# A change to a kernel

A Trainium2 kernel in raw Bass for eight cores. Each change is traced through the code before it is run; then its result is given, and at the end why.

## The inputs

From the reference program:

~~~python
D_MODEL = 1024
BATCH = 1
SEQ = 512
DEPTH = 1
N_META = 16
MLA_HEADS = 8
QK_NOPE_DIM = 128
QK_ROPE_DIM = 64
V_HEAD_DIM = 128
Q_LORA_RANK = 384
KV_LORA_RANK = 256
ROPE_THETA = 10000.0
Q_BLOCK = 128
SOFTMAX_SCALE = (QK_NOPE_DIM + QK_ROPE_DIM) ** -0.5
D_ATTN = MLA_HEADS * V_HEAD_DIM
SSM_HEADS = 16
SSM_HEAD_DIM = 64
SSM_GROUPS = 2
HEADS_PER_GROUP = SSM_HEADS // SSM_GROUPS
SSM_STATE = 128
SSM_CONV = 4
CHUNK = 128
D_SSM = SSM_HEADS * SSM_HEAD_DIM
D_XBC = D_SSM + 2 * SSM_GROUPS * SSM_STATE
D_MIX = D_ATTN + D_SSM
D_FF = 2816
FFN_CONV = 3
EPS = 1e-6
IN_SPLITS = (Q_LORA_RANK, KV_LORA_RANK, QK_ROPE_DIM, D_SSM, D_XBC, SSM_HEADS)
D_IN = sum(IN_SPLITS)
kernel_name = 'hymba_mla_ssd_convffn_layer'
_drawn_inputs = setup_inputs
def setup_inputs(seed: int = 0) -> dict:
    key = jax.random.key(seed)
    ks = jax.random.split(key, 26)
    f32 = jnp.float32
    def nrm(k, shape, scale):
        return scale * jax.random.normal(k, shape, f32)
    def gain(k, n):
        return 1.0 + 0.05 * jax.random.normal(k, (DEPTH, n), f32)
    dt0 = jnp.exp(jax.random.uniform(ks[17], (DEPTH, SSM_HEADS), f32, math.log(1e-3), math.log(1e-1)))
    return {
        'x': nrm(ks[0], (BATCH, SEQ, D_MODEL), 1.0),
        'meta_tokens': nrm(ks[1], (N_META, D_MODEL), 1.0),
        'norm_mix_pre': gain(ks[2], D_MODEL),
        'norm_mix_post': gain(ks[3], D_MODEL),
        'norm_ffn_pre': gain(ks[4], D_MODEL),
        'norm_ffn_post': gain(ks[5], D_MODEL),
        'w_in': nrm(ks[6], (DEPTH, D_MODEL, D_IN), D_MODEL ** -0.5),
        'q_a_norm': gain(ks[7], Q_LORA_RANK),
        'w_uq': nrm(ks[8], (DEPTH, Q_LORA_RANK, MLA_HEADS, QK_NOPE_DIM + QK_ROPE_DIM), Q_LORA_RANK ** -0.5),
        'kv_a_norm': gain(ks[9], KV_LORA_RANK),
        'w_ukv': nrm(ks[10], (DEPTH, KV_LORA_RANK, MLA_HEADS, QK_NOPE_DIM + V_HEAD_DIM), KV_LORA_RANK ** -0.5),
        'attn_out_norm': gain(ks[11], D_ATTN),
        'ssm_conv_w': nrm(ks[12], (DEPTH, SSM_CONV, D_XBC), SSM_CONV ** -0.5),
        'ssm_conv_b': nrm(ks[13], (DEPTH, D_XBC), 0.02),
        'ssm_dt_bias': dt0 + jnp.log(-jnp.expm1(-dt0)),
        'ssm_A_log': jnp.log(jax.random.uniform(ks[14], (DEPTH, SSM_HEADS), f32, 1.0, 16.0)),
        'ssm_D': 1.0 + 0.1 * jax.random.normal(ks[15], (DEPTH, SSM_HEADS), f32),
        'ssm_norm': gain(ks[16], D_SSM),
        'w_out': nrm(ks[18], (DEPTH, D_MIX, D_MODEL), D_MIX ** -0.5),
        'w_up': nrm(ks[19], (DEPTH, D_MODEL, 2 * D_FF), D_MODEL ** -0.5),
        'ffn_conv_w': nrm(ks[20], (DEPTH, FFN_CONV, 2 * D_FF), FFN_CONV ** -0.5),
        'ffn_conv_b': nrm(ks[21], (DEPTH, 2 * D_FF), 0.02),
        'w_down': nrm(ks[22], (DEPTH, D_FF, D_MODEL), D_FF ** -0.5),
    }
def setup_inputs(seed=0):
    import zlib
    import numpy as np
    out = dict(_drawn_inputs(seed))
    spreads = {}
    factors = {'ssm_conv_b': 3.247, 'ffn_conv_b': 3.312}
    for name, (base, spread) in spreads.items():
        noise = np.random.default_rng([zlib.crc32(name.encode()), seed]).standard_normal(out[name].shape)
        drawn = base * np.exp(spread * noise) if base else spread * noise
        out[name] = __import__('jax').numpy.asarray(drawn.astype(out[name].dtype))
    for name, factor in factors.items():
        out[name] = (out[name] * factor).astype(out[name].dtype)
    return out
~~~

## The kernel

This version passes the check below. Parts that the changes do not touch are left out, as marked.

~~~python
from contextlib import ExitStack
import concourse.bass as bass
import numpy as np
from concourse import mybir
F32 = mybir.dt.float32
F32R = mybir.dt.float32r
BF16 = mybir.dt.bfloat16
ALU = mybir.AluOpType
ACT = mybir.ActivationFunctionType
AX = mybir.AxisListType
P = 128
BANK = 512
CORES = 8
D, SEQ, META = 1024, 512, 16
TOK = META + SEQ
OWN = SEQ // CORES
HALO = 2
WIN = OWN + HALO
W0 = TOK - WIN
HALF = TOK // 2
KD = D // P
HEADS, NOPE, ROPE, DV = 8, 128, 64, 128
R_Q, R_KV = 384, 256
KQ, KKV = R_Q // P, R_KV // P
SCALE = float(NOPE + ROPE) ** -0.5
SH, SP, GROUPS, STATE, TAPS = 16, 64, 2, 128, 4
D_SSM = SH * SP
XT = D_SSM // P
HG = SH // GROUPS
GC = HG * SP
CT = XT + 2 * GROUPS
PAST = 4
KEYT = PAST + 1
D_FF, FTAPS = 2816, 3
KF = D_FF // P
CF = 2 * KF
UPC = KF // 2
ROWS = HEADS * WIN
RT = 5
RW = 106
CWIN = 70
EPS = 1e-6
NEG = -1e30
V_PRE = 0
V_QA = V_PRE + KD
V_KVA = V_QA + KQ
V_ATT = V_KVA + KKV
V_SN = V_ATT + HEADS
V_FF = V_SN + XT
V_CW = V_FF + KD
V_CB = V_CW + TAPS * CT
V_FW = V_CB + CT
V_FB = V_FW + FTAPS * CF
V_DTB = V_FB + CF
V_AL = V_DTB + 1
V_VALID = V_AL + 1
NV = V_VALID + PAST
STREAM = (
# ... lines 59 to 67 left out
    + [(f"xs{m}", D, True) for m in range(XT)]
    + [(f"out{k}", D, True) for k in range(2 * KD)]
    + [(f"up{i}", D, True) for i in range(4 * UPC)]
    + [(f"dn{j}", D, True) for j in range(KF)]
)
AT = {name: i for i, (name, _, _) in enumerate(STREAM)}
SPLITS = [name for name, _, split in STREAM if split]
SPLIT_AT = {name: j for j, name in enumerate(SPLITS)}
SLOTS = 9
PARTS = 7
EXTRA = 8
MORE = 5
FFN = AT["up0"]
POOL_ACT = 8
X2_BANKS = (6, 7, 0, 1)
PIECES = ((0, 0, 512), (1, 512, 768), (5, 768, 1024))
POOL_UPPER = ("up5", "up7")
LAST = 4
LEAD = 4
def slot_at(i):
    if i < FFN:
        return i % SLOTS
    if i < FFN + EXTRA:
        return SLOTS + i - FFN
    turn = (i - FFN - EXTRA) % (SLOTS + EXTRA)
    return (FFN + turn) % SLOTS if turn < SLOTS else turn
def part_at(j):
    first = SPLIT_AT["up0"]
    if j < first:
        return j % PARTS
    turn = (j - first) % (PARTS + MORE)
    return PARTS + turn if turn < MORE else (first + turn - MORE) % PARTS
def before(place, i):
    return [b for b in range(i) if place(b) == place(i)]
def on_pool(j):
    name = SPLITS[j]
    if name.startswith("dn"):
        i = j - SPLIT_AT["dn0"]
        return i in (0, 1, 2, 5, 7, 8, 10, 11, 12, 15, 19)
    if name.startswith("up"):
        return int(name[2:]) % 2 == 1
    return name.startswith("xs") or (j > SPLIT_AT["z0"] and (j % 3 == 2 if name[0] in "zo" else j % 2 == 1))
def ffn_plan(c, i):
    return SPLIT_AT["up0"] + 4 * c + PARTS + min(c, 4) + i
def ahead(last, lead):
    last = min(last, len(SPLITS) - 1)
    return max(j for j in range(len(SPLITS)) if j <= last or AT[SPLITS[j]] <= AT[SPLITS[last]] + lead)
def upper_count(j):
    return sum(SPLITS[i] not in POOL_UPPER for i in range(j + 1))
def lower_count(j):
    return sum(on_pool(i) == on_pool(j) for i in range(j + 1))
def layer(nc, x_t, x_win, weights, vectors, skip, gains, cos, sin, rope_win, score_mask, y_t):
    with ExitStack() as ctx:
        def sem(name):
            return ctx.enter_context(nc.semaphore(name))
        top = [(nc.sbuf_base + 63) // 64 * 64]
        def size(shape, dt):
            n = 4 if dt != BF16 else 2
            for s in shape[1:]:
                n *= s
            return n
        def fixed(name, shape, dt=F32):
            t = nc.alloc_sbuf_tensor_at(name, shape, dt, offset=top[0])
            top[0] += (size(shape, dt) + 63) // 64 * 64
            return t
        TB = 4 * TOK
# ... lines 134 to 139 left out
        after = fixed("after", [P, P])
# ... lines 141 to 175 left out
        POOL = 28
        def at(name, shape, off, dt=F32):
            assert off * TB + size(shape, dt) <= POOL * TB, name
            return nc.alloc_sbuf_tensor_at(name, shape, dt, offset=pool0 + int(off * TB))
# ... lines 180 to 226 left out
        ssm_t = at("ssm_t", [P, XT, WIN], 5)
        ssm_hi = at("ssm_hi", [P, XT, WIN], 6, F32R)
        ssm_lo = at("ssm_lo", [P, XT, WIN], 7, F32R)
        gain_b = at("gain_post_and_last", [WIN, 2, D], 8)
        off = [o_x]
        def late(name, shape, dt=F32):
            t = nc.alloc_sbuf_tensor_at(name, shape, dt, offset=off[0])
            off[0] += (size(shape, dt) + 63) // 64 * 64
            assert off[0] <= o_x_end
            return t
        act2 = late("act_parts", [P, KF, 2 * OWN], F32R)
        x2t = late("x2_t", [P, KD, WIN])
        x2hi = late("x2_hi", [P, KD, WIN], F32R)
        x2lo = late("x2_lo", [P, KD, WIN], F32R)
# ... lines 241 to 243 left out
        cv = [late(f"ffn_conv_{i}", [P, 4, OWN]) for i in range(2)]
        mix_n = at("mix_n", [WIN, D], 0)
        junk = at("junk", [WIN, D], 2)
        th = [at(f"ffn_tanh_{i}", [P, 2, OWN], 4 + i / 2) for i in range(2)]
        act_f = [at(f"act_{i}", [P, 2, OWN], 5 + i / 2) for i in range(2)]
        y_sum = at("y_sum", [OWN, D], 6)
        fold = at("fold", [OWN, D], 0)
        y_out = at("y_out", [OWN, D], 4)
        ring0 = top[0]
        assert ring0 + SLOTS * 4 * D <= nc.sbuf_usable_end, (ring0, nc.sbuf_usable_end)
# ... lines 254 to 261 left out
        ps = ctx.enter_context(nc.psum_tensor("ps", [P, 8, BANK], F32))
        s_x = [sem(f"x_landed_{k}") for k in range(KD)]
        s_vec, s_tab, s_xw, s_gain, s_h1_own, s_out = (
            sem(n) for n in ("vectors_landed", "tables_landed", "x_window_landed", "gains_landed", "h1_own_landed",
                             "out_written"))
        s_land = [sem(f"block_landed_{i}") for i in range(SLOTS + EXTRA)]
        s_used = sem("block_multiplied")
# ... lines 269 to 306 left out
        s_ydiag, s_yo, s_yg, s_yn, s_yt, s_ytc, s_shi, s_slo = (
            sem(n) for n in ("y_diag", "y_off_scaled", "y_gated", "y_normed", "y_turned",
                             "ssm_t", "ssm_hi", "ssm_lo"))
        s_mix, s_mixsq, s_mixb, s_down, s_ysq2, s_yb = (
            sem(n) for n in ("mix_half_done", "mix_squared", "mix_bias", "down_piece_done", "y_piece_squared", "y_bias"))
        s_rpost, s_h1, s_rff, s_h1t, s_x2, s_x2hi, s_x2lo = (
            sem(n) for n in ("rstd_post", "h1_ready", "rstd_ffn", "h1_turned", "x2_t", "x2_hi",
                             "x2_lo"))
        s_uc, s_ut, s_fconv, s_fth, s_actf, s_acthi, s_actlo = (
            sem(n) for n in ("u_copied", "u_turned", "ffn_conv", "ffn_tanh", "act_ready", "act_hi", "act_lo"))
        s_vtap = sem("value_tap")
        s_fold, s_ysum, s_rlast, s_y = (
            sem(n) for n in ("fold_copied", "y_summed", "rstd_last", "y_out_ready"))
        def slot_of(name):
            return slot_at(AT[name]), len(before(slot_at, AT[name]))
        def landed(name):
            slot, n = slot_of(name)
            return s_land[slot], 16 * (n + 1)
        def used(name):
            return s_used, AT[name] + 1
        def block_of(name):
            return ring[slot_of(name)[0]][:, 0:STREAM[AT[name]][1]]
        def lower_of(name):
            return wlo[slot_of(name)[0]][:, 0:STREAM[AT[name]][1]]
        def pair(b, r=P, w=HALF):
            return ps[0:r, 2 * b:2 * b + 2, 0:w]
        def two(ap):
            return ap.rearrange("p (a b) -> p a b", a=2)
        def rows(r):
            return min(RW, ROWS - RW * r)
        def key_rows(t):
            return P if t < PAST else TOK - PAST * P
        WHOLE = ((0, HALF), (HALF, TOK))
        TILES = [("kd", 80, WHOLE), ("kv0", P, WHOLE), ("kv1", P, WHOLE), ("B0", P, WHOLE), ("B1", P, WHOLE),
                 ("C0", P, ((TOK - CWIN, TOK),)), ("C1", P, ((TOK - CWIN, TOK),))] + \
                [(f"xs{m}", P, WHOLE) for m in range(XT)]
        TILE = {name: n for n, (name, _, _) in enumerate(TILES)}
        CONVS = ["B0", "B1", "C0", "C1"] + [f"xs{m}" for m in range(XT)]
        CONV_CH = {"B0": XT, "B1": XT + 1, "C0": XT + 2, "C1": XT + 3} | {f"xs{m}": m for m in range(XT)}
        ST_SSQ, ST_RQ, ST_NM, ST_DEN, ST_RDEN, ST_Y, ST_TAIL, ST_LAST, ST_OSQ, ST_EPS = 0, 2, 4, 10, 16, 22, 30, 40, 50, 60
        eps = stat[:, ST_EPS:ST_EPS + 1]
        def col(c, n=P):
            return stat[0:n, c:c + 1]
        block = ctx.enter_context(nc.Block())
        @block.sync
        def _(sp):
            def load(i):
                name, n, _ = STREAM[i]
                slot = slot_at(i)
                if before(slot_at, i):
                    sp.wait_ge(s_used, before(slot_at, i)[-1] + 1)
                sp.dma_start(ring[slot][:, 0:n], weights[name]).then_inc(s_land[slot], 16)
            sp.dma_start(vec[:, :], vectors).then_inc(s_vec, 16)
            sp.dma_start(x32[:, 0, :], x_t[:, 0, :]).then_inc(s_x[0], 16)
            load(0)
            for k in range(1, KD):
                sp.dma_start(x32[:, k, :], x_t[:, k, :]).then_inc(s_x[k], 16)
            load(1)
            sp.dma_start(mask32[:, :], score_mask).then_inc(s_tab, 16)
            sp.dma_start(cos_t[:, :], cos).then_inc(s_tab, 16)
            sp.dma_start(sin_t[:, :], sin).then_inc(s_tab, 16)
            sp.dma_start(rope_q[:, :, :], rope_win).then_inc(s_tab, 16)
            sp.dma_start(skip_b[:, :], skip.broadcast_to([WIN, SH])).then_inc(s_tab, 16)
            for i in range(2, AT["xs0"]):
                load(i)
            sp.dma_start(xw[:, :], x_win).then_inc(s_xw, 16)
            for i in range(AT["xs0"], AT["out2"]):
                load(i)
            sp.wait_ge(s_alo, 1)
            for e in (0, 1, 5, 6):
                load(AT[f"up{e}"])
            for i in range(AT["out2"], AT["out4"]):
                load(i)
            sp.wait_ge(s_M, 1)
            load(AT["up2"])
            for i in range(AT["out4"], AT["out8"]):
                load(i)
            sp.wait_ge(s_alo, 1)
            sp.dma_start(gain_b[:, :, :], gains.unsqueeze(0).broadcast_to([WIN, 2, D])).then_inc(s_gain, 16)
            for i in range(AT["out8"], AT["up0"]):
                load(i)
            sp.wait_ge(s_ydiag, GROUPS)
            load(AT["up4"])
            load(AT["up7"])
            sp.wait_ge(s_yn, GROUPS)
            load(AT["up3"])
            for i in range(AT["up8"], len(STREAM)):
                load(i)
            for p, (_, c0, c1) in enumerate(PIECES):
                sp.wait_ge(s_y, p + 1)
                sp.dma_start(y_t[:, c0:c1], y_out[:, c0:c1]).then_inc(s_out, 16)
            sp.wait_ge(s_out, 16 * len(PIECES))
        @block.gpsimd
        def _(pool):
            n = [0]
            def step(ins):
                ins.then_inc(s_pool, 1)
                n[0] += 1
            def done():
                pool.wait_ge(s_pool, n[0])
            made = [0]
            def lower_upto(last, lead=LEAD):
                while made[0] <= ahead(last, lead):
                    j = made[0]
                    made[0] += 1
                    if on_pool(j):
                        w = STREAM[AT[SPLITS[j]]][1]
                        if SPLITS[j] in POOL_UPPER:
                            pool.wait_ge(*landed(SPLITS[j]))
                            pool.wait_ge(s_used, AT[SPLITS[before(part_at, j)[-1]]] + 1)
                            pool.tensor_copy(whi[part_at(j)][:, 0:w], block_of(SPLITS[j])).then_inc(s_hip, 1)
                            pool.wait_ge(s_hip, POOL_UPPER.index(SPLITS[j]) + 1)
                        else:
                            pool.wait_ge(s_hi, upper_count(j))
                        pool.tensor_tensor(lower_of(SPLITS[j]), block_of(SPLITS[j]),
                                           whi[part_at(j)][:, 0:w].bitcast(F32), ALU.subtract).then_inc(s_lop, 1)
# ... lines 423 to 456 left out
            def over_l(ap):
                return ap.unsqueeze(2).broadcast_to([WIN, SH, WIN])
            def over_h(ap):
                return ap.unsqueeze(1).broadcast_to([WIN, SH, WIN])
# ... lines 461 to 469 left out
            pool.wait_ge(s_kvturn, 1)
            pool.tensor_tensor(kv_lo[:, :, :], kv_t[:, :, :], kv_hi[:, :, :].bitcast(F32), ALU.subtract).then_inc(s_kvlo, 1)
            pool.wait_ge(s_decx, 1)
            pool.tensor_tensor(dec[:, :, :], dec[:, :, :], over_l(smt[0:WIN, PAST, 0:SH]), ALU.mult)\
# ... lines 474 to 481 left out
            pool.wait_ge(s_skipd, 1)
            pool.wait_ge(s_decm, 1)
            pool.tensor_tensor(dec[:, :, :], dec[:, :, :], skip_d[:, :, :], ALU.add).then_inc(s_M, 1)
            for b in range(POOL_ACT):
                lower_upto(ffn_plan(b + 2, 2), 0)
                pool.wait_ge(s_acthi, b + 1)
                pool.tensor_tensor(act2[:, 2 * b:2 * b + 2, OWN:], act_f[b % 2][:, :, :],
                                   act2[:, 2 * b:2 * b + 2, 0:OWN].bitcast(F32), ALU.subtract).then_inc(s_actlo, 1)
            lower_upto(len(SPLITS) - 1)
        @block.scalar
        def _(act):
            sc = nc.scalar
            n = [0]
            def step(ins):
                ins.then_inc(s_act, 1)
                n[0] += 1
            def done():
                act.wait_ge(s_act, n[0])
            made = [0]
            def upper_upto(last, lead=LEAD):
                while made[0] <= ahead(last, lead):
                    j = made[0]
                    made[0] += 1
                    if SPLITS[j] in POOL_UPPER:
                        continue
                    w = STREAM[AT[SPLITS[j]]][1]
                    act.wait_ge(*landed(SPLITS[j]))
                    if before(part_at, j):
                        act.wait_ge(s_used, AT[SPLITS[before(part_at, j)[-1]]] + 1)
                    sc.activation(whi[part_at(j)][:, 0:w], block_of(SPLITS[j]), ACT.Copy).then_inc(s_hi, 1)
            def rstd(dst, src, scale, signal=None, r=P):
                step(sc.activation(dst, src, ACT.Ln, scale=scale, bias=eps[0:r]))
                done()
                ins = sc.activation(dst, dst, ACT.Exp, scale=-0.5)
                if signal is None:
                    step(ins)
                else:
                    ins.then_inc(signal, 1)
            def rstd_of_parts(dst, last, bias, bias_ready, squared, signal):
                act.wait_ge(*bias_ready)
                act.wait_ge(*squared)
                step(sc.activation(dst, last, ACT.Ln, scale=1.0 / D, bias=bias))
                done()
                sc.activation(dst, dst, ACT.Exp, scale=-0.5).then_inc(signal, 1)
# ... lines 526 to 582 left out
            def tanh_of(name, w=TOK):
                i = CONVS.index(name)
                act.wait_ge(s_conv, i + 1)
                if i:
                    act.wait_ge(s_silu, i)
                sc.activation(tanh_c[:, 0:w], conv[i % 2][:, 0:w], ACT.Tanh).then_inc(s_tanh, 1)
# ... lines 589 to 620 left out
            def turned(r):
                act.wait_ge(s_T, r + 1)
                w = rows(r)
                step(sc.activation(probs_t[:, 0:PAST, RW * r:RW * r + w],
                                   ps[:, 4, 0:PAST * w].rearrange("p (t q) -> p t q", q=w), ACT.Copy))
                sc.activation(probs_t[0:TOK - PAST * P, PAST, RW * r:RW * r + w], ps[0:TOK - PAST * P, 5, 0:w],
                              ACT.Copy).then_inc(s_pt, 1)
# ... lines 628 to 663 left out
            def xs_copies(m):
                act.wait_ge(s_xturn, m + 1)
                sc.activation(xs_tok[:, m * P:(m + 1) * P], ps[0:WIN, 5, 0:P], ACT.Copy).then_inc(s_xw_tok, 1)
            def state_copy(d):
                act.wait_ge(s_st, d + 1)
                sc.activation(state[:, 2 * d * P:2 * (d + 1) * P], ps[:, 6, 0:2 * P], ACT.Copy).then_inc(s_stc, 1)
# ... lines 670 to 725 left out
            def u_copy(c):
                act.wait_ge(*used(f"up{4 * c + 3}"))
                act.wait_ge(s_rff, 1)
                if c >= 2:
                    act.wait_ge(s_ut, c - 1)
                sc.activation(u_tm[c % 2][:, :], ps[0:WIN, 4 + c % 2, :], ACT.Copy,
                              scale=col(ST_TAIL + 5, WIN)).then_inc(s_uc, 1)
            def value_tap(b):
                act.wait_ge(s_ut, b + 1)
                if b >= 2:
                    act.wait_ge(s_actf, b - 1)
                w, bias = V_FW + 2 * CF + KF + 2 * b, V_FB + KF + 2 * b
                sc.activation(cv[b % 2][:, 2, :], ps[:, 2 + b % 2, 2:2 + OWN], ACT.Identity, scale=vec[:, w:w + 1],
                              bias=vec[:, bias:bias + 1]).then_inc(s_vtap, 1)
            for c in range(UPC + 2):
                if c < UPC - 1:
                    upper_upto(ffn_plan(c, 2), 0)
                    u_copy(c)
                    upper_upto(ffn_plan(c, 1), 0)
                if c >= 2:
                    b = c - 2
                    if c == UPC:
                        upper_upto(SPLIT_AT["dn10"], 0)
                    act.wait_ge(s_actf, b + 1)
                    sc.activation(act2[:, 2 * b:2 * b + 2, 0:OWN], act_f[b % 2][:, :, :], ACT.Copy).then_inc(s_acthi, 1)
                if 1 <= c <= UPC:
                    b = c - 1
                    value_tap(b)
                    if c == UPC - 2:
                        upper_upto(SPLIT_AT["dn7"], 0)
                        u_copy(UPC - 1)
                    if c < UPC:
                        upper_upto(ffn_plan(c, 5 if c < UPC - 1 else 3), 0)
                    else:
                        upper_upto(SPLIT_AT["dn14"], 0)
                    act.wait_ge(s_fconv, b + 1)
                    if b >= 2:
                        act.wait_ge(s_actf, b - 1)
                    sc.activation(th[b % 2][:, :, :], cv[b % 2][:, 0:2, :], ACT.Tanh).then_inc(s_fth, 1)
            upper_upto(len(SPLITS) - 1)
            sc.preload_act_table_set("natural_log_exp_and_others")
            def fold_piece(p):
                bank, c0, c1 = PIECES[p]
                act.wait_ge(*((s_down, p + 1) if p < 2 else used(f"dn{KF - 1}")))
                sc.activation(fold[:, c0:c1], ps[OWN:2 * OWN, bank, 0:c1 - c0], ACT.Copy).then_inc(s_fold, 1)
            def square_piece(p):
                act.wait_ge(s_ysum, p + 1)
                _, c0, c1 = PIECES[p]
                sc.activation(junk[0:OWN, c0:c1], y_sum[:, c0:c1], ACT.Square, accum_out=col(ST_LAST + p, OWN))\
                    .then_inc(s_ysq2, 1)
            done()
            fold_piece(0)
            fold_piece(1)
            square_piece(0)
            fold_piece(2)
            square_piece(1)
            square_piece(2)
            rstd_of_parts(col(ST_LAST + 4, OWN), col(ST_LAST + 2, OWN), col(ST_LAST + 3, OWN), (s_yb, 2), (s_ysq2, 3),
                          s_rlast)
        @block.vector
        def _(dve):
            ve = nc.vector
            n = [0]
            def step(ins):
                ins.then_inc(s_dve, 1)
                n[0] += 1
            def done():
                dve.wait_ge(s_dve, n[0])
            made = [0]
            def lower_upto(last, lead=LEAD):
                while made[0] <= ahead(last, lead):
                    j = made[0]
                    made[0] += 1
                    if not on_pool(j):
                        w = STREAM[AT[SPLITS[j]]][1]
                        dve.wait_ge(s_hi, upper_count(j))
                        ve.tensor_tensor(lower_of(SPLITS[j]), block_of(SPLITS[j]),
                                         whi[part_at(j)][:, 0:w].bitcast(F32), ALU.subtract).then_inc(s_lov, 1)
            def bias_of(dst, src, squared, signal):
                dve.wait_ge(squared, 1)
                ve.tensor_scalar(dst, src, 1.0 / D, EPS, ALU.mult, ALU.add).then_inc(signal, 1)
            def heads(ap, e=SP):
                return ap.rearrange("p (h e) -> p h e", e=e)
# ... lines 809 to 877 left out
                def tap(t):
                    return vech[:, t * CT + c:t * CT + c + 1]
# ... lines 880 to 888 left out
            def silu(name):
                i = CONVS.index(name)
                w = WIN if name[0] == "C" else TOK
                dst = {"B": b_t, "C": c_t}[name[0]][:, int(name[1]), :] if name[0] in "BC" else conv[i % 2][:, :]
                dve.wait_ge(s_tanh, i + 1)
                ve.scalar_tensor_tensor(dst, tanh_c[:, 0:w], 1.0, conv[i % 2][:, 0:w], ALU.add, ALU.mult)\
                    .then_inc(s_silu, 1)
# ... lines 896 to 911 left out
            def turned_by(table, half=None):
                t = rope_q[:, table, :] if half is None else rope_q[:, table, half]
                return t.unsqueeze(1).broadcast_to([WIN, HEADS, t.shape[-1]])
# ... lines 915 to 942 left out
            def probs_lower(r):
                dve.wait_ge(s_pt, r + 1)
                w, k = rows(r), TOK - PAST * P
                q = slice(RW * r, RW * r + w)
                ve.tensor_tensor(probs_lo[:, :, q], ps[:, 4, 0:PAST * w].rearrange("p (t q) -> p t q", q=w),
                                 probs_t[:, 0:PAST, q].bitcast(F32), ALU.subtract).then_inc(s_plo, 1)
                ve.tensor_tensor(probs_lo_end[:, q], ps[0:k, 5, 0:w], probs_t[0:k, PAST, q].bitcast(F32), ALU.subtract)\
                    .then_inc(s_plo, 1)
# ... lines 951 to 978 left out
            def weigh(m):
                dve.wait_ge(s_xturn, m + 1)
                if m >= 4:
                    dve.wait_ge(s_st, m // 2 - 1)
                w = w_st[:, :, 2 * m:2 * m + 2].unsqueeze(3).broadcast_to([P, PAST, 2, SP])
                ve.tensor_tensor(xdte[m // 2 % 2][:, :, m % 2 * P:(m % 2 + 1) * P].rearrange("p t (h e) -> p t h e", e=SP),
                                 ps[:, 4, :].rearrange("p (t h e) -> p t h e", h=2, e=SP), w, ALU.mult)\
                    .then_inc(s_xdte, 1)
# ... lines 987 to 1031 left out
            lower_upto(SPLIT_AT["up3"], 0)
            dve.wait_ge(s_gain, 16)
            dve.wait_ge(s_xw, 16)
            for half in range(2):
                cols = slice(half * BANK, (half + 1) * BANK)
                dve.wait_ge(s_mixsq, half + 1)
                step(ve.tensor_tensor(mix_n[:, cols], ps[0:WIN, 2 + half, :], gain_b[:, 0, cols], ALU.mult))
                if half == 0:
                    bias_of(col(ST_TAIL + 2, WIN), col(ST_TAIL, WIN), s_mixsq, s_mixb)
            dve.wait_ge(s_rpost, 1)
            done()
            def residual(q):
                cols = slice(q * D // 4, (q + 1) * D // 4)
                ve.scalar_tensor_tensor(h1[:, cols], mix_n[:, cols], col(ST_TAIL + 3, WIN), xw[:, cols], ALU.mult,
                                        ALU.add).then_inc(s_h1, 1)
            def ffn_in(q):
                dve.wait_ge(s_h1t, q + 1)
                ve.tensor_tensor(x2t[:, 2 * q:2 * q + 2, :],
                                 ps[:, X2_BANKS[q], 0:2 * WIN].rearrange("p (t q) -> p t q", q=WIN),
                                 vec[:, V_FF + 2 * q:V_FF + 2 * q + 2].unsqueeze(2).broadcast_to([P, 2, WIN]),
                                 ALU.mult).then_inc(s_x2, 1)
            def ffn_in_lower(q):
                t = slice(2 * q, 2 * q + 2)
                dve.wait_ge(s_x2hi, q + 1)
                ve.tensor_tensor(x2lo[:, t, :], x2t[:, t, :], x2hi[:, t, :].bitcast(F32), ALU.subtract)\
                    .then_inc(s_x2lo, 1)
# ... lines 1058 to 1068 left out
            def ffn_chunk(b):
                dve.wait_ge(s_ut, b + 1)
                if b >= 2:
                    dve.wait_ge(s_actf, b - 1)
                src, dst = (ps[:, 6 + b % 2, :], ps[:, 2 + b % 2, :]), cv[b % 2]
                for t in (2, 1, 0):
                    for i in (0, 1, 3) if t == 2 else range(4):
                        j = 2 * b + i % 2
                        if i < 2:
                            w, bias = vecf[:, t, j:j + 1], vecf[:, FTAPS, j:j + 1]
                        else:
                            w = vec[:, V_FW + t * CF + KF + j:V_FW + t * CF + KF + j + 1]
                            bias = vec[:, V_FB + KF + j:V_FB + KF + j + 1]
                        if t == 2 and i == 3:
                            dve.wait_ge(s_vtap, b + 1)
                        x = src[i // 2][:, i % 2 * WIN + t:i % 2 * WIN + t + OWN]
                        if t == 2:
                            ins = ve.tensor_scalar(dst[:, i, :], x, w, bias, ALU.mult, ALU.add)
                        else:
                            ins = ve.scalar_tensor_tensor(dst[:, i, :], x, w, dst[:, i, :], ALU.mult, ALU.add)
                        if t == 0 and i == 3:
                            ins.then_inc(s_fconv, 1)
                        else:
                            step(ins)
                    if t:
                        done()
            def gate(b):
                dst = cv[b % 2]
                dve.wait_ge(s_fth, b + 1)
                if b >= 2:
                    dve.wait_ge(s_acthi, b - 1)
                    dve.wait_ge(s_actlo, b - 1)
                dve.wait_ge(s_fconv, b + 1)
                step(ve.scalar_tensor_tensor(act_f[b % 2][:, :, :], th[b % 2][:, :, :], 1.0, dst[:, 0:2, :], ALU.add,
                                             ALU.mult))
                done()
                ve.tensor_tensor(act_f[b % 2][:, :, :], act_f[b % 2][:, :, :], dst[:, 2:4, :], ALU.mult)\
                    .then_inc(s_actf, 1)
            def act_lower(b):
                if b == POOL_ACT:
                    dve.wait_ge(s_actlo, POOL_ACT)
                dve.wait_ge(s_acthi, b + 1)
                ve.tensor_tensor(act2[:, 2 * b:2 * b + 2, OWN:], act_f[b % 2][:, :, :],
                                 act2[:, 2 * b:2 * b + 2, 0:OWN].bitcast(F32), ALU.subtract).then_inc(s_actlo, 1)
            for c in range(UPC + 2):
                if c < UPC - 1:
                    lower_upto(ffn_plan(c, 2), 0)
                    if c >= 2 and c - 2 >= POOL_ACT:
                        act_lower(c - 2)
                if c == UPC:
                    lower_upto(SPLIT_AT["dn6"], 0)
                if 1 <= c <= UPC:
                    ffn_chunk(c - 1)
                    if c < UPC - 1:
                        lower_upto(ffn_plan(c, 4), 0)
                    if c >= UPC - 1:
                        act_lower(c - 2)
                        lower_upto(SPLIT_AT["dn5" if c < UPC else "dn10"], 0)
                    gate(c - 1)
                    if c >= UPC - 1:
                        lower_upto(SPLIT_AT["dn10" if c < UPC else "dn17"], 0)
            act_lower(UPC - 1)
            lower_upto(len(SPLITS) - 1)
            def add_parts(p):
                bank, c0, c1 = PIECES[p]
                dve.wait_ge(s_fold, p + 1)
                ve.tensor_tensor(y_sum[:, c0:c1], ps[0:OWN, bank, 0:c1 - c0], fold[:, c0:c1], ALU.add).then_inc(s_ysum, 1)
            def gain_piece(p):
                _, c0, c1 = PIECES[p]
                dve.wait_ge(s_ysum, p + 1)
                step(ve.tensor_tensor(y_out[:, c0:c1], y_sum[:, c0:c1], gain_b[0:OWN, 1, c0:c1], ALU.mult))
            add_parts(0)
            add_parts(1)
            gain_piece(0)
            add_parts(2)
            bias_of(col(ST_LAST + 3, OWN), col(ST_LAST, OWN), s_ysq2, s_yb)
            gain_piece(1)
            dve.wait_ge(s_ysq2, 2)
            dve.wait_ge(s_yb, 1)
            ve.scalar_tensor_tensor(col(ST_LAST + 3, OWN), col(ST_LAST + 1, OWN), 1.0 / D, col(ST_LAST + 3, OWN), ALU.mult,
                                    ALU.add).then_inc(s_yb, 1)
            gain_piece(2)
            dve.wait_ge(s_rlast, 1)
            dve.wait_ge(s_h1_own, 16)
            done()
            for _, c0, c1 in PIECES:
                cols = slice(c0, c1)
                ve.scalar_tensor_tensor(y_out[:, cols], y_out[:, cols], col(ST_LAST + 4, OWN), h1_own[:, cols], ALU.mult,
                                        ALU.add).then_inc(s_y, 1)
        @block.tensor
        def _(pe):
            mm = nc.tensor.matmul
            def split_ready(name):
                j = SPLIT_AT[name]
                pe.wait_ge(s_lop if on_pool(j) else s_lov, lower_count(j))
                return whi[part_at(j)], lower_of(name)
            def turn(out_ap, in_ap, k):
                return nc.tensor.transpose(out_ap, in_ap, ident[0:k, 0:k])
            def tile(name, follow_x=False):
                n = TILE[name]
                _, m, halves = TILES[n]
# ... lines 1170 to 1180 left out
            def rows_by(outs, x_hi, x_lo, hi, lo, cols, first, last):
                for out, w in zip(outs, cols):
                    mm(out, x_hi, hi[:, w], start=first, stop=False)
                    mm(out, x_lo, hi[:, w], start=False, stop=False)
                    ins = mm(out, x_hi, lo[:, w], start=False, stop=last)
                return ins
            HALVES = (slice(0, BANK), slice(BANK, 2 * BANK))
# ... lines 1188 to 1309 left out
            def turn_probs(r):
                w = rows(r)
                for t in range(KEYT):
                    k = key_rows(t)
                    out = ps[:, 4, t * w:(t + 1) * w] if t < PAST else ps[0:k, 5, 0:w]
                    ins = turn(out, probs[r % 2][0:w, t * P:t * P + k], w)
                ins.then_inc(s_T, 1)
            def z_rows(k):
                hi, lo = split_ready(f"z{k}")
                rows_by([ps[0:WIN, 6, :], ps[0:WIN, 7, :]], xhi[:, k, win], xlo[:, k, win], hi, lo, HALVES, k == 0,
                        k == KD - 1).then_inc(s_used, 1)
# ... lines 1321 to 1377 left out
            def past_state(d):
                pe.wait_ge(s_xdte, 2 * d + 2)
                pe.wait_ge(*((s_stc, d) if d else (s_at, 1)))
                g = d // (XT // 2 // GROUPS)
                for t in range(PAST):
                    ins = mm(ps[:, 6, 0:2 * P], b_tok[:, t, g * STATE:(g + 1) * STATE], xdte[d % 2][:, t, :],
                             start=t == 0, stop=t == PAST - 1)
                ins.then_inc(s_st, 1)
            def attn_out(k):
                hi, lo = split_ready(f"out{k}")
                rows_by([ps[0:WIN, 2, :], ps[0:WIN, 3, :]], attn_hi[:, k, :], attn_lo[:, k, :], hi, lo, HALVES, k == 0,
                        False).then_inc(s_used, 1)
# ... lines 1390 to 1402 left out
            def turn_y(g):
                pe.wait_ge(s_yn, g + 1)
                for k in range(4):
                    ins = turn(ps[:, 4 + g, k * WIN:(k + 1) * WIN], y_n[:, (4 * g + k) * P:(4 * g + k + 1) * P], WIN)
                ins.then_inc(s_yt, 1)
# ... lines 1408 to 1464 left out
            def turn_h1(q):
                pe.wait_ge(s_h1, q + 1)
                for k in range(2):
                    c = (2 * q + k) * P
                    ins = turn(ps[:, X2_BANKS[q], k * WIN:(k + 1) * WIN], h1[:, c:c + P], WIN)
                ins.then_inc(s_h1t, 1)
            turn_h1(0)
            turn_h1(1)
            def turn_u(c):
                pe.wait_ge(s_uc, c + 1)
                if c >= 2:
                    pe.wait_ge(s_fconv, c - 1)
                for i in range(4):
                    ins = turn(ps[:, (6, 2)[i // 2] + c % 2, i % 2 * WIN:(i % 2 + 1) * WIN],
                               u_tm[c % 2][:, i * P:(i + 1) * P], WIN)
                ins.then_inc(s_ut, 1)
            for c in range(UPC):
                for i in range(4):
                    if c == 0:
                        pe.wait_ge(s_x2lo, i + 1)
                    if c >= 2 and i == 0:
                        pe.wait_ge(s_uc, c - 1)
                    hi, lo = split_ready(f"up{4 * c + i}")
                    for kk in range(2):
                        k = 2 * i + kk
                        ins = rows_by([ps[0:WIN, 4 + c % 2, :]], x2hi[:, k, :], x2lo[:, k, :], hi, lo, [HALVES[kk]],
                                      k == 0, k == KD - 1)
                    ins.then_inc(s_used, 1)
                    if c == 0 and i < 2:
                        turn_h1(i + 2)
                if c:
                    turn_u(c - 1)
            def down(j, pieces):
                if j % 2 == 0:
                    pe.wait_ge(s_actlo, j // 2 + 1)
                hi, lo = split_ready(f"dn{j}")
                for bank, c0, c1 in pieces:
                    mm(ps[:, bank, 0:c1 - c0], act2[:, j, :], hi[:, c0:c1], start=j == 0, stop=False)
                    ins = mm(ps[:, bank, 0:c1 - c0], act2[:, j, :], lo[:, c0:c1], start=False, stop=j == KF - 1)
                return ins
            for j in range(KF - LAST):
                if j == 2:
                    turn_u(UPC - 1)
                down(j, PIECES).then_inc(s_used, 1)
            for piece in PIECES:
                for j in range(KF - LAST, KF):
                    ins = down(j, (piece,))
                    if piece == PIECES[-1]:
                        ins.then_inc(s_used, 1)
                if piece != PIECES[-1]:
                    ins.then_inc(s_down, 1)
def rope_tables(dim, theta=10000.0):
    f = np.float32
    inv = (f(theta) ** (-np.arange(0, dim, 2, dtype=f) / f(dim))).astype(f)
    ang = inv[:, None] * np.arange(TOK, dtype=f)[None, :]
    c, s = np.cos(ang).astype(f), np.sin(ang).astype(f)
    return np.concatenate([c, c]), np.concatenate([-s, s])
def columns(v):
    return np.ascontiguousarray(v).reshape(-1, P).T
def k_tiles(w):
    return w.reshape(w.shape[0] // P, P, w.shape[1]).transpose(1, 0, 2)
# ... lines 1526 to 1560 left out
def kernel(x, meta_tokens, norm_mix_pre, norm_mix_post, norm_ffn_pre, norm_ffn_post, w_in, q_a_norm, w_uq, kv_a_norm,
# ... lines 1562 to 1574 left out
    gains = np.concatenate([np.asarray(norm_mix_post), np.asarray(norm_ffn_post)])
# ... lines 1576 to 1578 left out
    for core in range(CORES):
# ... lines 1580 to 1600 left out
    dram = {name: nc.dram_tensor(name, a.shape, F32, kind="ExternalInput").ap() for name, a in maps[0].items()}
    y = nc.dram_tensor("y_own_d", (OWN, D), F32, kind="ExternalOutput").ap()
# ... lines 1603 to 1607 left out
~~~

## The check

Each version is built for the chip and then run in the instruction-level simulator with its race detector on. The run must end, and the outputs must be finite and agree with the reference within bounds. A version can fail by a data race, a semaphore race, a deadlock, NaN or inf, wrong values, a read of memory that it has not written, or a refusal by the build. The simulator fills memory that was never written with NaN and refuses most reads of bytes that still belong to an earlier tile.

## Change 1, to the kernel above

~~~diff
--- before.py
+++ after.py
@@ -68,7 +68,7 @@
     + [(f"xs{m}", D, True) for m in range(XT)]
     + [(f"out{k}", D, True) for k in range(2 * KD)]
     + [(f"up{i}", D, True) for i in range(4 * UPC)]
-    + [(f"dn{j}", D, True) for j in range(KF)]
+    + [(f"dn{j}", D, False) for j in range(KF)]
 )
 AT = {name: i for i, (name, _, _) in enumerate(STREAM)}
 SPLITS = [name for name, _, split in STREAM if split]
@@ -78,11 +78,8 @@
 EXTRA = 8
 MORE = 5
 FFN = AT["up0"]
-POOL_ACT = 8
 X2_BANKS = (6, 7, 0, 1)
-PIECES = ((0, 0, 512), (1, 512, 768), (5, 768, 1024))
 POOL_UPPER = ("up5", "up7")
-LAST = 4
 LEAD = 4
 def slot_at(i):
     if i < FFN:
@@ -101,9 +98,6 @@
     return [b for b in range(i) if place(b) == place(i)]
 def on_pool(j):
     name = SPLITS[j]
-    if name.startswith("dn"):
-        i = j - SPLIT_AT["dn0"]
-        return i in (0, 1, 2, 5, 7, 8, 10, 11, 12, 15, 19)
     if name.startswith("up"):
         return int(name[2:]) % 2 == 1
     return name.startswith("xs") or (j > SPLIT_AT["z0"] and (j % 3 == 2 if name[0] in "zo" else j % 2 == 1))
@@ -227,14 +221,14 @@
         ssm_t = at("ssm_t", [P, XT, WIN], 5)
         ssm_hi = at("ssm_hi", [P, XT, WIN], 6, F32R)
         ssm_lo = at("ssm_lo", [P, XT, WIN], 7, F32R)
-        gain_b = at("gain_post_and_last", [WIN, 2, D], 8)
+        gain_b = at("gain_post_and_last", [P, 2, D], 8)
         off = [o_x]
         def late(name, shape, dt=F32):
             t = nc.alloc_sbuf_tensor_at(name, shape, dt, offset=off[0])
             off[0] += (size(shape, dt) + 63) // 64 * 64
             assert off[0] <= o_x_end
             return t
-        act2 = late("act_parts", [P, KF, 2 * OWN], F32R)
+        act = late("act", [P, KF, OWN])
         x2t = late("x2_t", [P, KD, WIN])
         x2hi = late("x2_hi", [P, KD, WIN], F32R)
         x2lo = late("x2_lo", [P, KD, WIN], F32R)
@@ -245,9 +239,6 @@
         mix_n = at("mix_n", [WIN, D], 0)
         junk = at("junk", [WIN, D], 2)
         th = [at(f"ffn_tanh_{i}", [P, 2, OWN], 4 + i / 2) for i in range(2)]
-        act_f = [at(f"act_{i}", [P, 2, OWN], 5 + i / 2) for i in range(2)]
-        y_sum = at("y_sum", [OWN, D], 6)
-        fold = at("fold", [OWN, D], 0)
         y_out = at("y_out", [OWN, D], 4)
         ring0 = top[0]
         assert ring0 + SLOTS * 4 * D <= nc.sbuf_usable_end, (ring0, nc.sbuf_usable_end)
@@ -307,16 +298,15 @@
         s_ydiag, s_yo, s_yg, s_yn, s_yt, s_ytc, s_shi, s_slo = (
             sem(n) for n in ("y_diag", "y_off_scaled", "y_gated", "y_normed", "y_turned",
                              "ssm_t", "ssm_hi", "ssm_lo"))
-        s_mix, s_mixsq, s_mixb, s_down, s_ysq2, s_yb = (
-            sem(n) for n in ("mix_half_done", "mix_squared", "mix_bias", "down_piece_done", "y_piece_squared", "y_bias"))
+        s_mix, s_mixsq, s_mixb, s_ysq2, s_yb = (
+            sem(n) for n in ("mix_half_done", "mix_squared", "mix_bias", "y_half_squared", "y_bias"))
         s_rpost, s_h1, s_rff, s_h1t, s_x2, s_x2hi, s_x2lo = (
             sem(n) for n in ("rstd_post", "h1_ready", "rstd_ffn", "h1_turned", "x2_t", "x2_hi",
                              "x2_lo"))
-        s_uc, s_ut, s_fconv, s_fth, s_actf, s_acthi, s_actlo = (
-            sem(n) for n in ("u_copied", "u_turned", "ffn_conv", "ffn_tanh", "act_ready", "act_hi", "act_lo"))
+        s_uc, s_ut, s_fconv, s_fth, s_actf = (
+            sem(n) for n in ("u_copied", "u_turned", "ffn_conv", "ffn_tanh", "act_ready"))
         s_vtap = sem("value_tap")
-        s_fold, s_ysum, s_rlast, s_y = (
-            sem(n) for n in ("fold_copied", "y_summed", "rstd_last", "y_out_ready"))
+        s_rlast, s_y = sem("rstd_last"), sem("y_out_ready")
         def slot_of(name):
             return slot_at(AT[name]), len(before(slot_at, AT[name]))
         def landed(name):
@@ -382,7 +372,7 @@
             for i in range(AT["out4"], AT["out8"]):
                 load(i)
             sp.wait_ge(s_alo, 1)
-            sp.dma_start(gain_b[:, :, :], gains.unsqueeze(0).broadcast_to([WIN, 2, D])).then_inc(s_gain, 16)
+            sp.dma_start(gain_b[:, :, :], gains.unsqueeze(0).broadcast_to([P, 2, D])).then_inc(s_gain, 16)
             for i in range(AT["out8"], AT["up0"]):
                 load(i)
             sp.wait_ge(s_ydiag, GROUPS)
@@ -392,10 +382,11 @@
             load(AT["up3"])
             for i in range(AT["up8"], len(STREAM)):
                 load(i)
-            for p, (_, c0, c1) in enumerate(PIECES):
-                sp.wait_ge(s_y, p + 1)
-                sp.dma_start(y_t[:, c0:c1], y_out[:, c0:c1]).then_inc(s_out, 16)
-            sp.wait_ge(s_out, 16 * len(PIECES))
+            for half in range(2):
+                cols = slice(half * BANK, (half + 1) * BANK)
+                sp.wait_ge(s_y, half + 1)
+                sp.dma_start(y_t[:, cols], y_out[:, cols]).then_inc(s_out, 16)
+            sp.wait_ge(s_out, 16 * 2)
         @block.gpsimd
         def _(pool):
             n = [0]
@@ -482,11 +473,6 @@
             pool.wait_ge(s_skipd, 1)
             pool.wait_ge(s_decm, 1)
             pool.tensor_tensor(dec[:, :, :], dec[:, :, :], skip_d[:, :, :], ALU.add).then_inc(s_M, 1)
-            for b in range(POOL_ACT):
-                lower_upto(ffn_plan(b + 2, 2), 0)
-                pool.wait_ge(s_acthi, b + 1)
-                pool.tensor_tensor(act2[:, 2 * b:2 * b + 2, OWN:], act_f[b % 2][:, :, :],
-                                   act2[:, 2 * b:2 * b + 2, 0:OWN].bitcast(F32), ALU.subtract).then_inc(s_actlo, 1)
             lower_upto(len(SPLITS) - 1)
         @block.scalar
         def _(act):
@@ -742,45 +728,26 @@
                     upper_upto(ffn_plan(c, 2), 0)
                     u_copy(c)
                     upper_upto(ffn_plan(c, 1), 0)
-                if c >= 2:
-                    b = c - 2
-                    if c == UPC:
-                        upper_upto(SPLIT_AT["dn10"], 0)
-                    act.wait_ge(s_actf, b + 1)
-                    sc.activation(act2[:, 2 * b:2 * b + 2, 0:OWN], act_f[b % 2][:, :, :], ACT.Copy).then_inc(s_acthi, 1)
                 if 1 <= c <= UPC:
                     b = c - 1
                     value_tap(b)
                     if c == UPC - 2:
-                        upper_upto(SPLIT_AT["dn7"], 0)
+                        upper_upto(len(SPLITS) - 1)
                         u_copy(UPC - 1)
                     if c < UPC:
                         upper_upto(ffn_plan(c, 5 if c < UPC - 1 else 3), 0)
-                    else:
-                        upper_upto(SPLIT_AT["dn14"], 0)
                     act.wait_ge(s_fconv, b + 1)
                     if b >= 2:
                         act.wait_ge(s_actf, b - 1)
                     sc.activation(th[b % 2][:, :, :], cv[b % 2][:, 0:2, :], ACT.Tanh).then_inc(s_fth, 1)
             upper_upto(len(SPLITS) - 1)
             sc.preload_act_table_set("natural_log_exp_and_others")
-            def fold_piece(p):
-                bank, c0, c1 = PIECES[p]
-                act.wait_ge(*((s_down, p + 1) if p < 2 else used(f"dn{KF - 1}")))
-                sc.activation(fold[:, c0:c1], ps[OWN:2 * OWN, bank, 0:c1 - c0], ACT.Copy).then_inc(s_fold, 1)
-            def square_piece(p):
-                act.wait_ge(s_ysum, p + 1)
-                _, c0, c1 = PIECES[p]
-                sc.activation(junk[0:OWN, c0:c1], y_sum[:, c0:c1], ACT.Square, accum_out=col(ST_LAST + p, OWN))\
-                    .then_inc(s_ysq2, 1)
-            done()
-            fold_piece(0)
-            fold_piece(1)
-            square_piece(0)
-            fold_piece(2)
-            square_piece(1)
-            square_piece(2)
-            rstd_of_parts(col(ST_LAST + 4, OWN), col(ST_LAST + 2, OWN), col(ST_LAST + 3, OWN), (s_yb, 2), (s_ysq2, 3),
+            done()
+            act.wait_ge(*used(f"dn{KF - 1}"))
+            for half in range(2):
+                sc.activation(junk[0:OWN, half * BANK:(half + 1) * BANK], ps[half * OWN:(half + 1) * OWN, half, :],
+                              ACT.Square, accum_out=col(ST_LAST + half, OWN)).then_inc(s_ysq2, 1)
+            rstd_of_parts(col(ST_LAST + 4, OWN), col(ST_LAST + 1, OWN), col(ST_LAST + 3, OWN), (s_yb, 1), (s_ysq2, 2),
                           s_rlast)
         @block.vector
         def _(dve):
@@ -1035,7 +1002,7 @@
             for half in range(2):
                 cols = slice(half * BANK, (half + 1) * BANK)
                 dve.wait_ge(s_mixsq, half + 1)
-                step(ve.tensor_tensor(mix_n[:, cols], ps[0:WIN, 2 + half, :], gain_b[:, 0, cols], ALU.mult))
+                step(ve.tensor_tensor(mix_n[:, cols], ps[0:WIN, 2 + half, :], gain_b[0:WIN, 0, cols], ALU.mult))
                 if half == 0:
                     bias_of(col(ST_TAIL + 2, WIN), col(ST_TAIL, WIN), s_mixsq, s_mixb)
             dve.wait_ge(s_rpost, 1)
@@ -1093,66 +1060,30 @@
                     if t:
                         done()
             def gate(b):
-                dst = cv[b % 2]
+                dst, out = cv[b % 2], act[:, 2 * b:2 * b + 2, :]
                 dve.wait_ge(s_fth, b + 1)
-                if b >= 2:
-                    dve.wait_ge(s_acthi, b - 1)
-                    dve.wait_ge(s_actlo, b - 1)
                 dve.wait_ge(s_fconv, b + 1)
-                step(ve.scalar_tensor_tensor(act_f[b % 2][:, :, :], th[b % 2][:, :, :], 1.0, dst[:, 0:2, :], ALU.add,
-                                             ALU.mult))
+                step(ve.scalar_tensor_tensor(out, th[b % 2][:, :, :], 1.0, dst[:, 0:2, :], ALU.add, ALU.mult))
                 done()
-                ve.tensor_tensor(act_f[b % 2][:, :, :], act_f[b % 2][:, :, :], dst[:, 2:4, :], ALU.mult)\
-                    .then_inc(s_actf, 1)
-            def act_lower(b):
-                if b == POOL_ACT:
-                    dve.wait_ge(s_actlo, POOL_ACT)
-                dve.wait_ge(s_acthi, b + 1)
-                ve.tensor_tensor(act2[:, 2 * b:2 * b + 2, OWN:], act_f[b % 2][:, :, :],
-                                 act2[:, 2 * b:2 * b + 2, 0:OWN].bitcast(F32), ALU.subtract).then_inc(s_actlo, 1)
-            for c in range(UPC + 2):
+                ve.tensor_tensor(out, out, dst[:, 2:4, :], ALU.mult).then_inc(s_actf, 1)
+            for c in range(UPC + 1):
                 if c < UPC - 1:
                     lower_upto(ffn_plan(c, 2), 0)
-                    if c >= 2 and c - 2 >= POOL_ACT:
-                        act_lower(c - 2)
-                if c == UPC:
-                    lower_upto(SPLIT_AT["dn6"], 0)
-                if 1 <= c <= UPC:
+                if c:
                     ffn_chunk(c - 1)
-                    if c < UPC - 1:
-                        lower_upto(ffn_plan(c, 4), 0)
-                    if c >= UPC - 1:
-                        act_lower(c - 2)
-                        lower_upto(SPLIT_AT["dn5" if c < UPC else "dn10"], 0)
+                    lower_upto(ffn_plan(c, 4), 0)
                     gate(c - 1)
-                    if c >= UPC - 1:
-                        lower_upto(SPLIT_AT["dn10" if c < UPC else "dn17"], 0)
-            act_lower(UPC - 1)
-            lower_upto(len(SPLITS) - 1)
-            def add_parts(p):
-                bank, c0, c1 = PIECES[p]
-                dve.wait_ge(s_fold, p + 1)
-                ve.tensor_tensor(y_sum[:, c0:c1], ps[0:OWN, bank, 0:c1 - c0], fold[:, c0:c1], ALU.add).then_inc(s_ysum, 1)
-            def gain_piece(p):
-                _, c0, c1 = PIECES[p]
-                dve.wait_ge(s_ysum, p + 1)
-                step(ve.tensor_tensor(y_out[:, c0:c1], y_sum[:, c0:c1], gain_b[0:OWN, 1, c0:c1], ALU.mult))
-            add_parts(0)
-            add_parts(1)
-            gain_piece(0)
-            add_parts(2)
-            bias_of(col(ST_LAST + 3, OWN), col(ST_LAST, OWN), s_ysq2, s_yb)
-            gain_piece(1)
-            dve.wait_ge(s_ysq2, 2)
-            dve.wait_ge(s_yb, 1)
-            ve.scalar_tensor_tensor(col(ST_LAST + 3, OWN), col(ST_LAST + 1, OWN), 1.0 / D, col(ST_LAST + 3, OWN), ALU.mult,
-                                    ALU.add).then_inc(s_yb, 1)
-            gain_piece(2)
+            dve.wait_ge(*used(f"dn{KF - 1}"))
+            for half in range(2):
+                cols, r = slice(half * BANK, (half + 1) * BANK), slice(half * OWN, (half + 1) * OWN)
+                step(ve.tensor_tensor(y_out[:, cols], ps[r, half, :], gain_b[r, 1, cols], ALU.mult))
+                if half == 0:
+                    bias_of(col(ST_LAST + 3, OWN), col(ST_LAST, OWN), s_ysq2, s_yb)
             dve.wait_ge(s_rlast, 1)
             dve.wait_ge(s_h1_own, 16)
             done()
-            for _, c0, c1 in PIECES:
-                cols = slice(c0, c1)
+            for half in range(2):
+                cols = slice(half * BANK, (half + 1) * BANK)
                 ve.scalar_tensor_tensor(y_out[:, cols], y_out[:, cols], col(ST_LAST + 4, OWN), h1_own[:, cols], ALU.mult,
                                         ALU.add).then_inc(s_y, 1)
         @block.tensor
@@ -1494,25 +1425,18 @@
                         turn_h1(i + 2)
                 if c:
                     turn_u(c - 1)
-            def down(j, pieces):
-                if j % 2 == 0:
-                    pe.wait_ge(s_actlo, j // 2 + 1)
-                hi, lo = split_ready(f"dn{j}")
-                for bank, c0, c1 in pieces:
-                    mm(ps[:, bank, 0:c1 - c0], act2[:, j, :], hi[:, c0:c1], start=j == 0, stop=False)
-                    ins = mm(ps[:, bank, 0:c1 - c0], act2[:, j, :], lo[:, c0:c1], start=False, stop=j == KF - 1)
-                return ins
-            for j in range(KF - LAST):
+            def down(j):
+                pe.wait_ge(s_actf, j // 2 + 1)
+                pe.wait_ge(*landed(f"dn{j}"))
+                w = block_of(f"dn{j}")
+                for half in range(2):
+                    ins = mm(ps[half * OWN:(half + 1) * OWN, half, :], act[:, j, :], w[:, HALVES[half]], start=j == 0,
+                             stop=j == KF - 1)
+                ins.then_inc(s_used, 1)
+            for j in range(KF):
                 if j == 2:
                     turn_u(UPC - 1)
-                down(j, PIECES).then_inc(s_used, 1)
-            for piece in PIECES:
-                for j in range(KF - LAST, KF):
-                    ins = down(j, (piece,))
-                    if piece == PIECES[-1]:
-                        ins.then_inc(s_used, 1)
-                if piece != PIECES[-1]:
-                    ins.then_inc(s_down, 1)
+                down(j)
 def rope_tables(dim, theta=10000.0):
     f = np.float32
     inv = (f(theta) ** (-np.arange(0, dim, 2, dtype=f) / f(dim))).astype(f)
~~~

### Trace

1. The diff in order.
- `STREAM`: the `dn{j}` entries become `False`, so `SPLITS` ends at `up43`.
- `POOL_ACT`, `PIECES`, `LAST` and the `dn` arm of `on_pool` go.
- `gain_b` has P rows instead of WIN. `act2` becomes `act`, [P, 22, 64] F32. `act_f`, `y_sum` and `fold` go.
- `s_down`, `s_acthi`, `s_actlo`, `s_fold` and `s_ysum` go.
- Sync: gain DMA over 128 rows, and output in two halves.
- Pool: the eight `act2` subtractions go.
- Scalar: no `act2` copies, new `upper_upto` targets, and two Squares from PSUM banks 0 and 1.
- Vector: `gate` writes `act`, there is no `act_lower`, the loop has 12 trips, and the tail reads banks 0 and 1.
- Tensor: `down` uses plain F32 operands, with output in `ps[half*64:(half+1)*64, half, :]`.

2. Name `act`. In the scalar block `act` is the function's parameter, the engine. Does any scalar line need the buffer? The Copy into `act2` is removed, and the rest in the printed lines are `act.wait_ge`. The vector and tensor blocks name their parameters `dve` and `pe`, so `act[:, 2 * b:2 * b + 2, :]` and `act[:, j, :]` reach the tensor. Closed.

3. Space. `act` takes 22*64*4 = 5632 bytes where `act2` took 11264, so `x2t` and what follows move down 5632 bytes inside the old x region. `x2t` is first written after `s_h1t`, which follows h1, the output projection and the z rows. The three allocations at lines 241 to 243 are left out. `gain_b` keeps 8192 bytes per partition, but rows 66 to 127 are now written as well. Could they hit a live tensor there? A full-height tensor at those bytes would already meet rows 0 to 65 of the old DMA. Some lines of the pool map are left out, and no printed tensor lies there only in the upper rows.

4. Split counters. KF = 22 and UPC = 11, and `up43` is the last split. ACT at c=8 asks `ffn_plan(8, 2)` = up index 32+7+4+2 = 45, clamped to 43. `up43` shares a `whi` part with the split twelve earlier, `up31`, which belongs to chunk 7. PE chunk 7 needs `s_uc` >= 6, that is `u_copy(5)`, issued long before. The ring slot of `up43` was last used by `up26`, which is also earlier. DVE at c=8 asks for the same clamped end and waits on `s_hi`, which ACT posts without needing DVE's `ffn_chunk(7)`. No cycle.

5. Last chunks. ACT at c=9 runs `value_tap(8)`, then `upper_upto(len(SPLITS) - 1)` (nothing left), then `u_copy(10)`. That waits for `used("up43")` and `s_ut` >= 9. PE chunk 10 needs `s_uc` >= 9 (`u_copy(8)`, done) and lower parts that DVE finished at c=8. `turn_u(8)` came after chunk 9. Then `turn_u(9)` needs `s_uc` >= 10 and `s_fconv` >= 8, both available. `down(0)` and `down(1)` need `s_actf` >= 1. `turn_u(10)` needs `s_uc` >= 11 and `s_fconv` >= 9. DVE at c=11 runs `ffn_chunk(10)` on `s_ut` >= 11, and `gate(10)` lets `down(20)` pass with `s_actf` >= 11. No deadlock.

6. Pool. After `s_M` it only runs `lower_upto(len(SPLITS) - 1)`. `up5` and `up7` still wait on `landed` and on `s_used` of the earlier part; the others wait on `s_hi`. Every wait on `s_actlo` or `s_acthi` is gone with its increments.

7. `gate(b)`: first trip b=0 writes `act[:, 0:2, :]`, `done()`, multiplies in place, then increments `s_actf`. b=5 writes tiles 10 and 11, b=10 tiles 20 and 21. No tile is rewritten, so no reader has to release one. `th[b % 2]` is overwritten by Tanh only after `s_actf` >= b-1, which covers gate b-2. Closed.

8. `down`. The stationary operand is [128, 64] and the moving one [128, 512], both F32, for one bank. Output rows 64 to 127 start at partition 64, a legal column tile. Each bank has one group, started at j=0 and stopped at j=21, and banks 0 and 1 hold no other open group. `ffn_in` read banks 0 and 1 before `s_x2lo` reached 4. Weights come after `landed`; the next load into the slot waits on `s_used`, incremented on the second half's matmul. The Trainium skill's TensorE page states that matmuls complete in program order, so the first half is covered. `s_used` rises once per block and ends at `AT["dn21"] + 1`.

9. Tail arithmetic. Column 40 holds the first sum and column 41 the second. `bias_of` forms col40/D + EPS in column 43 after `s_ysq2` >= 1. The Ln takes col41 with scale 1/D and that bias, after `s_yb` >= 1 and `s_ysq2` >= 2. The final product waits for `s_rlast`, `s_h1_own` and `done()`. `y_out` (off 4 to 5.94) overlaps `th`, whose last reader is the finished gate. Inputs `ps[64:128]` and `gain_b[64:128]` start on the same partition, and only one of them is in PSUM. Values are right.

10. Tail access to PSUM. ACT: `act.wait_ge(*used(f"dn{KF - 1}"))`, then Square of `ps[0:64, 0, :]`, then of `ps[64:128, 1, :]`. DVE: `dve.wait_ge(*used(f"dn{KF - 1}"))`, then `tensor_tensor` from `ps[0:64, 0, :]`. Is there any wait between the two half-0 reads? Both are released by the same `s_used` value. DVE's wait on `s_ysq2` sits in `bias_of`, after its bank 0 read was issued. ACT waits on `s_yb` only in `rstd_of_parts`, after both Squares. Nothing orders them.

11. Half 1: `s_ysq2` >= 1 releases DVE's small `bias_of`, then it reads `ps[64:128, 1, :]`. ACT's second Square reads the same bank and quadrants, each 512 columns long. Again no wait covers it, since `s_ysq2` >= 2 is not asked by DVE.

12. Is read against read a fault? The Trainium skill's PSUM page says ScalarE-read with VectorE-read on one bank and quadrant raises `PSUM_COLLISION`, same bytes or not, and mostly returns wrong data. The printed code orders such pairs where data does not require it. The mix tail has `dve.wait_ge(s_mixsq, half + 1)` before reading bank 2 + half, and `ffn_chunk` waits on `s_vtap` before touching the bank that ACT's `value_tap` reads. The removed tail had `s_fold` in this role. Whether the simulator's detector reports two reads is the remaining doubt.

13. Weighing. Buffers, counters, deadlock and arithmetic close. The one open place is the tail, where ACT and DVE read bank 0 and then bank 1 in the same quadrants with no ordering, and both engines are released together. The forecast is a PSUM bank conflict, first at the half-0 reads; if read pairs go unreported, the version would pass.

Verdict before the run: it fails with a data race (chance of passing: 33 in 100).

### Result

The version failed with a data race.

~~~text
PsumBankConflict: PSUM bank conflict (core 0): Activation READ(ps) and the earlier DVE READ(ps) both use PSUM bank 0, partitions 0-31, and nothing orders them: the earlier instruction is DVE instruction #372 and engine Activation is only synchronized with DVE instructions through #371.
Prior Instruction I-1944 : DVE TensorTensor wait:S[block_multiplied]>=118 out=[dt.float32@y_out_165_set:[[1024, 64], [1, 512]]] in=[dt.float32@ps_set:[[4096, 64], [1, 512]], dt.float32@gain_post_and_last_150_set+1024:[[2048, 64], [1, 512]]] op=AluOpType.mult  update:S[vector_steps]++1
Current Instruction I-1216 : ACT Activation wait:S[block_multiplied]>=118 out=[dt.float32@junk_162_set:[[1024, 64], [1, 512]], dt.float32@stat_62_set+40:[[64, 64], [1, 1]]] in=[dt.float32@ps_set:[[4096, 64], [1, 512]], 0, 1, 0] func=ActivationFunctionType.Square  update:S[y_half_squared]++1
~~~

## Trying a fix

Step 10 found this: I-1944 (DVE #372) and I-1216 (ACT Square) both wait only for `block_multiplied` >= 118 and read bank 0. Step 11 has the bank 1 twin. DVE needs `s_ysq2` >= half + 1 before each read, as `s_mixsq` supplies in the mix tail.

~~~diff
--- before.py
+++ after.py
@@ -1077,4 +1077,5 @@
             for half in range(2):
                 cols, r = slice(half * BANK, (half + 1) * BANK), slice(half * OWN, (half + 1) * OWN)
+                dve.wait_ge(s_ysq2, half + 1)
                 step(ve.tensor_tensor(y_out[:, cols], ps[r, half, :], gain_b[r, 1, cols], ALU.mult))
                 if half == 0:
~~~

Each Square completes before DVE reads its bank, so both read pairs become ordered. ACT posts both `s_ysq2` counts before it waits on `s_yb`, and DVE posts `s_yb` after count 1, so no cycle forms. Both increments come from ACT in order, and no space changes. The remaining risk is a fault that the first message hid in the final product or in the values of the plain F32 down projection; it looks small. Chance of passing: 91 in 100.

The patched version passed the check.

The run confirms that one wait in the vector tail orders both read pairs and that no hidden fault or wrong value follows; it does not test the two halves separately, and the patched version was not run on a chip. The patch cures the fault. It gives up the overlap of the two reads of one bank, which is the fault itself, while ACT's bank 1 Square may still run beside DVE's bank 0 product.

## Why change 1 failed

The deciding rule is that two engines may not access one bank and quadrant together, reads included; it is in the message and on the Trainium skill's PSUM page. Before the change, `fold_piece` read partitions 64 to 127, `add_parts` read 0 to 63 after `s_fold`, and the Square read `y_sum` in SBUF. A chip would be harmed too: the page reports mostly wrong data for such overlapping reads (this kernel on a chip: not run).

The trace in hindsight. Step 10 decided it, by finding no wait between the two bank 0 reads; step 11 found the same in bank 1, which the patched version orders with the same `s_ysq2` wait. Steps 4, 5 and 12 each hold a false statement. Step 5 says "lower parts that DVE finished at c=8": `on_pool` gives `up41` and `up43` to Pool, and DVE already reaches the last split at c=7, since `ffn_plan(7, 4)` is up index 28+7+4+4 = 43. For the same reason step 4 is wrong that DVE at c=8 waits on `s_hi`: no split is left for it by then. The no-deadlock finding survives. Step 12 says that `s_fold` had the role of ordering such a pair where data does not require it, but `fold_piece` and `add_parts` read different quadrants, and the wait was needed for the data in `fold`. Step 3 rested partly on left-out allocations. The result settles step 12's doubt: the checker does report a pair of reads.

To carry over. When a tail is rewritten so that ScalarE and VectorE both read matmul results straight from PSUM after the same wait, check every bank and quadrant for a semaphore between the two reads, even though neither changes the data. Where one engine reads the halves in the same order behind the other, a wait for the other's first count covers only the first half. The second half is covered once the second count has been waited for, at that read or earlier.
